# A change to a kernel

A Trainium2 kernel in raw Bass. Each change is traced through the code before it is run; then its result is given, and at the end why.

## The inputs

From the reference program:

~~~python
D_MODEL = 1024
BATCH = 1
SEQ = 256
DEPTH = 2
GRID_W = 64
CTX_LEN = 256
HEAD_DIM = 64
ROPE_THETA = 10000.0
Q_BLOCK = 128
EPS = 1e-6
B_WIDTH = D_MODEL // 4
B_GROUPS = 4
B_GROUP_DIM = B_WIDTH // B_GROUPS
POOL_WINDOWS = (2, 4, 8, 16)
A_WIDTH = D_MODEL - B_WIDTH
A_Q_HEADS = A_WIDTH // HEAD_DIM
A_KV_HEADS = A_Q_HEADS // 3
A_GROUP = A_Q_HEADS // A_KV_HEADS
A_KV_WIDTH = A_KV_HEADS * HEAD_DIM
A_IN_WIDTH = A_WIDTH + 2 * A_KV_WIDTH + B_WIDTH
D_CH = D_MODEL // 4
C_QK_DIM = HEAD_DIM
C_V_DIM = 2 * HEAD_DIM
C_WIDTH = D_MODEL - D_CH
C_HEADS = C_WIDTH // C_V_DIM
CONV_WIDTH = 31
C_IN_WIDTH = 3 * C_WIDTH + 2 * D_CH
FFN_HIDDEN = -(-8 * D_MODEL // (3 * 256)) * 256
ALPHA = (2.0 * DEPTH) ** 0.25
BETA = (8.0 * DEPTH) ** -0.25
F32 = jnp.float32
N_MEM = 256
N_MIXERS = 2
D_MIX = D_MODEL
ML_HEADS = 4
ML_HEAD_DIM = 192
ML_WIDTH = ML_HEADS * ML_HEAD_DIM
ML_CHUNK = 64
RG_WIDTH = 768
RG_BLOCKS = 8
RG_BLOCK_DIM = RG_WIDTH // RG_BLOCKS
RG_CONV = 4
RG_C = 8.0
def setup_inputs(seed=0):
    out = dict(first_inputs(seed))
    for name, value in second_inputs(seed + 1).items():
        if name != "x":
            out[name + "_2"] = value
    return out
def setup_inputs(seed=0):
    import zlib
    import numpy as np
    out = dict(_drawn_inputs(seed))
    spreads = {}
    factors = {'ab_q_gain': 8.0,
     'ab_k_gain': 8.0,
     'ab_pool_scale': 8.0,
     'cd_lambda_q1': 4.581,
     'cd_lambda_k1': 8.0,
     'cd_lambda_q2': 8.0,
     'cd_lambda_k2': 8.0,
     'cd_subln_gain': 8.0,
     'cd_conv_b': 8.0,
     'cd_conv_ln_g': 8.0,
     'cd_conv_ln_b': 8.0,
     'ada_b': 4.349,
     'mlstm_norm_g_2': 8.0,
     'rglru_conv_b_2': 7.358,
     'rglru_b_a_2': 22.698,
     'rglru_b_x_2': 8.0,
     'ln1_b_2': 3.363,
     'peer_w_q_2': 7.512,
     'peer_subkeys_2': 7.503,
     'peer_u_2': 8.0,
     'peer_v_2': 7.542,
     'ln2_b_2': 3.558}
    for name, (base, spread) in spreads.items():
        noise = np.random.default_rng([zlib.crc32(name.encode()), seed]).standard_normal(out[name].shape)
        drawn = base * np.exp(spread * noise) if base else spread * noise
        out[name] = __import__('jax').numpy.asarray(drawn.astype(out[name].dtype))
    for name, factor in factors.items():
        out[name] = (out[name] * factor).astype(out[name].dtype)
    return out
~~~

## The kernel

This version passes the check below. Parts that the changes do not touch are left out, as marked.

~~~python
import math
from contextlib import ExitStack
import numpy as np
import concourse.bass as bass
from concourse import mybir
ALU = mybir.AluOpType
ACT = mybir.ActivationFunctionType
F32 = mybir.dt.float32
F32R = mybir.dt.float32r
BF16 = mybir.dt.bfloat16
U32 = mybir.dt.uint32
AX_X = mybir.AxisListType.X
P = 128
D = 1024
T = 256
KD = D // P
DEPTH = 2
HD = 64
# ... lines 19 to 28 left out
RB = 96
NRB = 8
RG_C = 8.0
MH = 4
MDH = 192
# ... lines 34 to 37 left out
ROOT_MIN = 2.0 ** -115
R = 6
SPLIT = 3
QUARTER = D // 4
PHASES = 3
CTX, LAT = 0, 1
Q_ORDER = [0, 3, 1, 4, 2, 5, 6, 9, 7, 10, 8, 11]
def const_layout():
    at, off = {}, 0
# ... lines 47 to 49 left out
        at[name] = (off, off + n)
# ... lines 51 to 53 left out
    at, off = {}, 0
# ... lines 55 to 61 left out
        at[name] = (off, off + n)
# ... lines 63 to 86 left out
HALVES = [slice(0, HD), slice(HD, P)]
# ... lines 88 to 107 left out
READ, WRITE = 12, 16
# ... lines 109 to 111 left out
    blocks, at = [], ADA_FIRST[l]
    for n in range(n_products):
        blocks.append((f"project{l}", tensor, 1, n))
        for _ in range(ADA_AFTER[l][n]):
# ... lines 116 to 119 left out
    runs, at = [], ADA_BESIDE_FIRST[l]
    for n in ADA_BESIDE[l]:
        for _ in range(n):
# ... lines 123 to 139 left out
    return range(*done)
WEIGHTS = [("ada0", "ada0", 2 * KD, 0)] + project_weights(0, "ab_in", 12) + beside_weights(0) + [
# ... lines 142 to 148 stand in the diff
    return weight_blocks(tensor) + (QUERIES if tensor.startswith("peer") else 0)
def weight_blocks(tensor):
    return TILES[tensor.rstrip("01")]
def first_block(stage):
    total = 0
    for name, tensor, n, *_ in WEIGHTS:
        if name == stage:
            return total
        total += blocks_of(tensor, n)
    raise KeyError(stage)
# ... lines 159 to 170 left out
def split_before(stage):
    total = 0
    for name, tensor, n, *lo in WEIGHTS:
        if name == stage:
            return total
        if tensor in ("cd_in",):
            total += lo[0] in split_tiles(int(name[-1]))
# ... lines 178 to 184 stand in the diff
    def __init__(self, eng, sem):
        self.eng, self.sem, self.n = eng, sem, 0
# ... lines 187 to 192 left out
        self.at = 0
    def steps(self, eng, n, unit, step, phases=2):
        per = math.lcm(R // math.gcd(R, unit), phases)
        if self.at == 0 and n > per:
            self.steps(eng, per, unit, step, phases)
            self.steps(eng, n - per, unit, lambda i, par, b: step(i + per, par, b), phases)
            return
        turns = n // per
        if turns < 2:
            turns = 0
        base = self.at
        def blocks(k, it):
            out = []
            for b in range(unit):
                s = base + k * unit + b
                out.append((s % R, s // R + it * (per * unit // R), s + it * (per * unit), s % SPLIT))
            return out
        if turns:
            with eng.Fori(0, turns) as it:
                for k in range(per):
                    step(it * per + k, k % phases, blocks(k, it))
        for i in range(turns * per, n):
            step(i, i % phases, blocks(i, 0))
        self.at += n * unit
def program(nc, a, out, spread_rows):
    ctx = ExitStack()
    with ctx:
        def sb(name, shape, dt=F32):
            return ctx.enter_context(nc.sbuf_tensor(name, shape, dt))
        def sem(name):
            return ctx.enter_context(nc.semaphore(name))
        C_AT, C_N = const_layout()
# ... lines 225 to 235 left out
        cols = sb("cols", [P, 128])
        neg_lam = sb("neg_lam", [P, 1])
        eps_col = sb("eps_col", [P, 3])
# ... lines 239 to 241 left out
        h_split = sb("h_split", [P, PHASES, 2, T], F32R)
        ps = ctx.enter_context(nc.psum_tensor("ps", [P, 8, 512], F32))
        wide = ps[:, 0:4, :].rearrange("p b (c n) -> p (b c) n", c=2)
        wide_from = {0: wide, 4: ps[:, 4:8, :].rearrange("p b (c n) -> p (b c) n", c=2)}
        pair = ps[:, 4:6, :]
        single = ps[:, 6:8, :]
        def const(name, rows=P, lo_row=0):
            lo, hi = C_AT[name]
# ... lines 250 to 262 left out
        PROJ, MIXED, WORK = 0, 13312, 18432
        proj = part(PROJ, 26, 512)
        mixed = part(MIXED, 10, 512)
# ... lines 266 to 276 left out
        probs = part(WORK, 2, 2, 512)
        probsT = part(WORK + 2048, 2, 1024)
# ... lines 279 to 340 left out
        s_ready, m_ready, e_ready, d_ready, t_ready, pt_first, pt_second, o_ready, o_out = (sem(n) for n in (
# ... lines 342 to 346 left out
        tile_high, tile_low = sem("tile_high"), sem("tile_low")
# ... lines 348 to 354 left out
        m_cast, m_weight, m_mask, m_score, m_st, m_sum, m_head = (sem(n) for n in (
            "m_broadcast", "m_weights", "m_masked", "m_scores", "m_weighted", "m_summed", "m_divided"))
# ... lines 357 to 362 stand in the diff
                "query_kept", "keys_scored", "best_of_half", "candidates_ready", "places_ready", "picked_products",
                "picks_shifted", "picks_exp", "picks_ready", "picks_turned", "picks_kept"))
# ... lines 365 to 372 left out
        rooted = sem("rooted")
# ... lines 374 to 409 left out
        def enter(eng, name):
            for e in "pavg":
                n = stages_of(e, name)
                if n:
                    eng.wait_ge(stage[e], n)
        def units_of(l):
            units = []
            if l == 0:
                for s in (CTX, LAT):
                    nk = T if s == CTX else 2 * T
                    for j in range(6):
                        kv = Q_ORDER[2 * j] // 3 // 2
                        assert [Q_ORDER[2 * j + half] // 3 for half in range(2)] == [2 * kv, 2 * kv + 1]
                        for r in range(2):
                            at = s * T + r * P
                            units.append(dict(
                                nk=nk, diff=False, q=[proj[rows, j, at:at + P] for rows in HALVES],
# ... lines 427 to 429 left out
            elif l == 1:
                for h in range(6):
                    for r in range(2):
                        units.append(dict(
                            nk=2 * T, diff=True, q=[proj[rows, h, r * P:(r + 1) * P] for rows in HALVES],
# ... lines 435 to 437 left out
            else:
                for j in range(2):
                    for r in range(2):
                        units.append(dict(
                            nk=T, diff=False, q=[proj[rows, 24 + j, r * P:(r + 1) * P] for rows in HALVES],
# ... lines 443 to 445 left out
                            out=mixed[:, (6 if l == 2 else 8) + j, r * P:(r + 1) * P]))
# ... lines 447 to 459 stand in the diff
        def rg_tiles():
            return [proj[0:RB, 0:8, T:2 * T], proj[0:RB, 8:16, T:2 * T], proj[0:RB, 16:24, 0:T],
                    proj[0:RB, 16:24, T:2 * T], mixed[0:RB, 0:8, T:2 * T]]
# ... lines 463 to 466 left out
        def _(sp):
            lo, hi = C_AT["pick"]
# ... lines 469 to 496 left out
            def stream_peer(l):
# ... lines 498 to 501 left out
                def pair(j, b):
# ... lines 503 to 612 left out
        def _(pe):
            place = RingPlace()
            n_out = [0, 0]
            n_unit, n_ln, n_hid, n_mean, n_back, n_split, n_tile = [0], [0], [0], [0], [0], [0], [0]
            mm = nc.tensor.matmul
            def leave():
                pe.drain().then_inc(stage["p"], 1)
            def wait_filled(blk):
                slot, turn, _, _ = blk
                pe.wait_ge(filled[slot], (turn + 1) * 16)
            def hold_clock(bank, n):
                for _ in range(n):
                    mm(ps[:, bank, 0:T], const("ident"), consts[:, 0:T], start=True, stop=True)
# ... lines 626 to 639 left out
            def ada(l):
                pe.wait_ge(cond_loaded, 16 * 2)
                pe.wait_ge(silu_done, 1)
                def turn(n):
                    pe.wait_ge(ada_rows, 6 * l + n + 1)
                    if n >= 2:
                        pe.wait_ge(ada_out, 6 * l + n - 1)
                    for c in range(2):
                        at = (n % 2) * QUARTER + c * P
                        last = mm(pair[:, n % 2, 8 * c:8 * (c + 1)], ada_row[:, at:at + P], const("pick"),
                                  start=True, stop=True)
                    last.then_inc(ada_turned, 1)
# ... lines 652 to 698 left out
            def project_split(l):
# ... lines 700 to 719 left out
                tiles = len(project_tiles(l))
# ... lines 721 to 742 left out
            def project_early(l):
                tiles = project_tiles(l)
# ... lines 745 to 828 left out
            def attend(l):
                units = units_of(l)
                if l == 0:
                    hold_clock(7, 5)
# ... lines 833 to 864 stand in the diff
                        pe.wait_ge(o_out, base + i)
                    chunks = u["nk"] // P
# ... lines 867 to 873 stand in the diff
                def norm_sums(v):
                    for h in range(MH):
# ... lines 876 to 881 left out
                def later_memory(m, b):
                    wait_filled(b)
                    pe.wait_ge(e_ready, base + 4)
# ... lines 885 to 899 left out
                if l == 2:
# ... lines 901 to 911 left out
                    pe.wait_ge(e_ready, base + 3)
# ... lines 913 to 923 left out
                    pe.wait_ge(mn_v, 4)
                    residual()
# ... lines 926 to 931 stand in the diff
                        place.steps(pe, 1, 1, lambda _, par, b: (wait_filled(b[0]), ada_block(m // (6 * KD), m // KD % 6, m % KD, b[0])))
                scores(0)
# ... lines 934 to 941 stand in the diff
                    piece = piece_beside(l, i - 2)
# ... lines 943 to 945 left out
                        beside(i)
# ... lines 947 to 960 stand in the diff
            def residual():
                for r in range(2):
                    for k in range(KD):
                        mm(ps[:, 2 * r + k // 4, (k % 4) * P:(k % 4 + 1) * P], x[:, LAT, k, r * P:(r + 1) * P], const("alpha"),
                           start=(k % 4 == 0), stop=False, skip_group_check=True)
# ... lines 966 to 983 left out
            def out_project(name, tiles, between={}):
                base = split_before(name)
                def one(i, par, b):
# ... lines 987 to 992 left out
                    last = accumulate(i, rhs, b[0], rows, i == len(tiles) - 1, sums_at(name))
                    last.then_inc(block_used, 1)
                for i in range(len(tiles)):
                    place.steps(pe, 1, 1, lambda _, par, b: one(i, par, b))
# ... lines 997 to 1004 stand in the diff
                    if i == 0:
                        wait_filled(b)
                        for r in range(2):
                            for c in range(2):
                                last = mm(ps[:, 2 * r + c, :], tile[:, r * P:(r + 1) * P], ring[0:rows, b[0], c * 512:(c + 1) * 512],
                                          start=False, stop=False, skip_group_check=True)
                        last.then_inc(block_used, 1)
                    else:
# ... lines 1013 to 1020 stand in the diff
                n = token_norm_of(name)
                to = wide_from[sums_at(name)]
                if name in ("hidden01", "out11", "hidden11"):
                    hold_clock(7, 7)
# ... lines 1025 to 1317 left out
            for l in (2, 3):
# ... lines 1319 to 1330 left out
                    project(res, PROJECT_MEMORY)
                leave()
# ... lines 1333 to 1339 stand in the diff
            def parts(b):
                for blk in b:
# ... lines 1342 to 1361 left out
        def _(act):
            place = RingPlace()
            n_unit, n_hid, n_sq, n_follow, n_x = [0], [0], [0], [0], [0]
            f = nc.scalar.activation
            def leave():
                act.drain().then_inc(stage["a"], 1)
# ... lines 1368 to 1383 left out
            def project_split(l):
                tiles, splits, first = project_tiles(l), split_tiles(l), first_block(f"project{l}")
# ... lines 1386 to 1389 left out
                for n, (j, _, nt, _) in enumerate(tiles):
                    act.wait_ge(block_used, first + n + 1)
                    f(proj[:, j, 0:nt], pair[:, n % 2, 0:nt], ACT.Copy).then_inc(tile_out[n % 2], 1)
# ... lines 1393 to 1398 left out
            def project_rglru():
                r, i_, a_, th = rg_tiles()[1:5]
# ... lines 1401 to 1413 left out
                act.wait_ge(rg_v, 1)
                f(cols[0:RB, 16:24], cols[0:RB, 8:16], ACT.Exp, scale=-1.0).then_inc(rg_a, 1)
# ... lines 1416 to 1420 left out
                sigmoids(12, 16).then_inc(rg_a, 1)
                act.wait_ge(rg_a, 2)
                act.wait_ge(rg_v, 2)
                decays(0, 4).then_inc(rg_decayed, 1)
# ... lines 1425 to 1438 stand in the diff
                splits = split_tiles(l) if l in (1,) else []
                def high(n):
                    place.at = product_block(l, n)
                    slot, turn, _, _ = ring_block(product_block(l, n))
                    act.wait_ge(filled[slot], (turn + 1) * 16)
                    if splits.index(n) >= SPLIT:
                        act.wait_ge(block_used, product_block(l, splits[splits.index(n) - SPLIT]) + 1)
                    f(w_split[:, split_place(l, n), 0, :], ring[:, slot, :], ACT.Copy).then_inc(w_high, 1)
                if splits:
                    high(1)
                    for k in range(KD):
                        act.wait_ge(mod_ready if l else lat_ready, k + 1)
                        f(x_split[:, 0, k, :], hT[:, k, T:2 * T], ACT.Copy).then_inc(x_high, 1)
                    n_x[0] += 1
                    high(2)
                for n, (j, _, nt, _) in enumerate(project_tiles(l)):
                    act.wait_ge(block_used, product_block(l, n) + 1)
                    f(proj[:, j, 0:nt], pair[:, n % 2, 0:nt], ACT.Copy).then_inc(early_out, 1)
                    if n + SPLIT in splits:
                        high(n + SPLIT)
                    if l == 0 and n < len(ROPE[0]):
# ... lines 1460 to 1462 left out
                        f(work[:, (n % 2) * 512:(n % 2 + 1) * 512], proj[:, j, :], ACT.Square).then_inc(squared, 1)
# ... lines 1464 to 1469 left out
                    if l == 1 and n == GLU - 1:
                        act.wait_ge(early_out, len(project_tiles(0)) + GLU)
                        f(glu_gate, proj[:, 20:22, 0:T], ACT.Sigmoid).then_inc(conv_a, 1)
# ... lines 1473 to 1481 left out
                if l == 0:
                    n_sq[0] += len(ROPE[0])
                    act.wait_ge(lam_sum, 1)
                    f(cols[:, 38:40], cols[:, 36:38], ACT.Exp).then_inc(lam_exp, 1)
# ... lines 1486 to 1491 left out
            def keep_ada(l, n, done):
                act.wait_ge(block_used, done)
                f(ada_row[:, (n % 2) * QUARTER:(n % 2 + 1) * QUARTER], ada_sum(l, n), ACT.Copy).then_inc(ada_rows, 1)
            def root(dst, src, eps):
                f(dst, src, ACT.Sqrt, bias=eps_col[0:dst.shape[0], eps:eps + 1]).then_inc(rooted, 1)
# ... lines 1497 to 1504 left out
            def attend(l):
                units = units_of(l)
# ... lines 1507 to 1512 left out
                def exps(i):
                    act.wait_ge(m_ready, base + i + 1)
                    if base + i >= 2:
# ... lines 1516 to 1522 stand in the diff
                def turned(i):
                    u = units[i]
                    act.wait_ge(t_ready, base + i + 1)
                    if base + i >= 2:
                        act.wait_ge(o_ready, base + i - 1)
                    half = 0 if u["diff"] else 1
                    f(probsT[:, i % 2, half * 512:half * 512 + u["nk"]], pair[:, half, 0:u["nk"]], ACT.Copy)\
# ... lines 1530 to 1536 stand in the diff
                n = len(units)
                if l == 2:
                    exps(0)
                    exps(1)
                    turned(0)
                    act.wait_ge(mn_v, 1)
                    f(norm_squares, mixed[:, 0:6, 0:T], ACT.Square).then_inc(mn_a, 1)
# ... lines 1544 to 1553 left out
                    heads(2)
                    turned(3)
                    keep_later(1)
# ... lines 1557 to 1562 stand in the diff
                exps(0)
                for i in range(n):
# ... lines 1565 to 1599 left out
            def token_norm(name, l, k12, split):
# ... lines 1601 to 1603 left out
                if split:
                    act.wait_ge(token_x, token_x_before(n + 1))
                    act.wait_ge(token_xa, token_x_before(n + 1))
                    for k in range(KD):
                        f(x_split[:, 0, k, :], x[:, LAT, k, :], ACT.Copy).then_inc(x_high, 1)
# ... lines 1609 to 1621 left out
            def input_highs(used):
                if used:
                    act.wait_ge(block_used, used)
                for k in range(KD):
                    act.wait_ge(h2_ready, KD * n_follow[0] + k + 1)
                    f(x_split[:, 0, k, :], h2[:, k, :], ACT.Copy).then_inc(x_high, 1)
                n_follow[0] += 1
                n_x[0] += 1
            def high_of(b, lag, rows=P):
                slot, turn, seq, w = b
# ... lines 1632 to 1637 stand in the diff
                    tile, rows = tiles[i]
                    place.steps(act, 1, 1, lambda _, par, b: high_of(b[0], SPLIT - 1, rows))
                    f(h_split[0:rows, i % PHASES, 0, :], tile, ACT.Copy).then_inc(tile_high, 1)
# ... lines 1641 to 1660 left out
            def keep_rows(name):
                for i in range(4):
                    if i < 3:
                        act.wait_ge(bank_ready, banks_ready_before(name) + i + 1)
                    else:
                        act.wait_ge(block_used, first_block(name) + blocks_in(name))
                    f(by_token[:, i // 2, (i % 2) * 512:(i % 2 + 1) * 512], ps[:, i, :], ACT.Copy).then_inc(rows_kept, 1)
# ... lines 1668 to 1803 left out
            for l in (2, 3):
                enter(act, f"project{l}")
                if l == 2:
                    first_highs("project2")
                    act.wait_ge(gates_v, 1)
                    f(work[0:MH, 768:1024], work[0:MH, 512:768], ACT.Exp, scale=-1.0).then_inc(gates_a, 1)
# ... lines 1810 to 1818 left out
                if l == 2:
                    enter(act, "mlstm")
                    for h in range(MH):
# ... lines 1822 to 1825 left out
                        for c in range(2):
                            at = (2 * (h % 2) + c) * T
                            f(work[:, at:at + T], pair[:, h % 2, 0:T], ACT.Exp, scale=-1.0,
                              bias=cols[:, c * MH + h:c * MH + h + 1]).then_inc(m_weight, 1)
                        f(work[:, 1024 + (h % 2) * T:1024 + (h % 2 + 1) * T], pair[:, h % 2, T:2 * T],
                          ACT.Exp).then_inc(m_weight, 1)
                    leave()
# ... lines 1833 to 1839 stand in the diff
        @block.vector
        def _(dve):
            chain = Chain(dve, chain_v)
            place = RingPlace()
            n_unit, n_follow, n_hid, n_sq, n_root, n_tile = [0], [0], [0], [0], [0], [0]
            v = nc.vector
            def leave():
                dve.drain().then_inc(stage["v"], 1)
            def inverse_root(t):
                n_root[0] += 1
                dve.wait_ge(rooted, n_root[0])
                chain(v.reciprocal(t, t))
            def head_norms():
# ... lines 1853 to 1855 left out
                dve.wait_ge(rooted, n_root[0])
                v.reciprocal(sub_columns, sub_columns).then_inc(sub_inverse, 1)
# ... lines 1858 to 1863 left out
            def rotate(l, i):
# ... lines 1865 to 1871 left out
                v.tensor_tensor(t, t, s, ALU.add).then_inc(roped, 1)
            def project_early(l):
# ... lines 1874 to 1876 left out
                def low(n):
                    slot = ring_block(product_block(l, n))[0]
                    dve.wait_ge(w_high, split_before(f"project{l}") + splits.index(n) + 1)
                    w = split_place(l, n)
                    v.tensor_tensor(w_split[:, w, 1, :], ring[:, slot, :], w_split[:, w, 0, :].bitcast(F32),
                                    ALU.subtract).then_inc(w_low, 1)
# ... lines 1883 to 1948 left out
            def attend(l):
                units = units_of(l)
                enter(dve, f"attend{l}")
                base = n_unit[0]
# ... lines 1953 to 1959 stand in the diff
                    b = 4 * (i % 2)
                    dve.wait_ge(e_ready, base + i + 1)
                    chain(v.reciprocal(cols[:, 24 + b:26 + b], cols[:, 16 + b:18 + b]))
                    one, two = (probs[:, i % 2, half, 0:units[i]["nk"]] for half in range(2))
                    if units[i]["diff"]:
                        v.tensor_scalar(cols[:, 26 + b:27 + b], cols[:, 25 + b:26 + b], neg_lam[:, 0:1], None, ALU.mult)
                        chain(v.tensor_scalar(one, one, cols[:, 24 + b:25 + b], None, ALU.mult))
                        last = v.scalar_tensor_tensor(one, two, cols[:, 26 + b:27 + b], one, ALU.mult, ALU.add)
                    else:
                        v.tensor_scalar(one, one, cols[:, 24 + b:25 + b], None, ALU.mult)
                        last = v.tensor_scalar(two, two, cols[:, 25 + b:26 + b], None, ALU.mult)
                    last.then_inc(d_ready, 1)
                def turned(i):
                    u = units[i]
# ... lines 1974 to 1980 stand in the diff
                        for rows, t in m_tiles(h, 0):
                            last = v.tensor_tensor(mixed[rows, t, 0:T], mixed[rows, t, 0:T], norm_means[rows, h, :],
                                                   ALU.subtract)
                    last.then_inc(mn_v, 1)
                def scaled(h):
                    dve.wait_ge(rooted, n_root[0] + 1 + h // 2)
# ... lines 1987 to 1993 left out
                if l == 2:
# ... lines 1995 to 2013 left out
                    for t in range(6):
                        v.scalar_tensor_tensor(mixed[:, t, 0:T], mixed[:, t, 0:T], param("mnorm", t),
                                               proj[:, 18 + t, 0:T], ALU.mult, ALU.mult)
                    n_unit[0] += n
# ... lines 2018 to 2023 stand in the diff
                    divided(i)
                    if i and not units[i - 1]["diff"]:
                        turned(i - 1)
# ... lines 2027 to 2034 stand in the diff
                    piece = piece_beside(l, i)
# ... lines 2036 to 2058 left out
            def gated_sum(name):
# ... lines 2060 to 2065 left out
                for k in range(KD):
                    complete(name, k)
                    v.scalar_tensor_tensor(res[:, k, :], wide_from[sums_at(name)][:, k, :], mod[:, l, part_ * KD + k, j:j + 1],
                                           x[:, s, k, :], ALU.mult, ALU.add).then_inc(res_ready, 1)
# ... lines 2070 to 2127 left out
            def out_lows(name, tiles, lo=1, hi=None):
                place.at = first_block(name) + lo
                base = split_before(name)
                for i in range(lo, hi or len(tiles)):
                    tile, rows = tiles[i]
                    place.steps(dve, 1, 1, lambda _, par, b: low_of(b[0], base + i, rows))
                    dve.wait_ge(tile_high, n_tile[0] + i)
                    v.tensor_tensor(h_split[0:rows, i % PHASES, 1, :], tile, h_split[0:rows, i % PHASES, 0, :].bitcast(F32),
                                    ALU.subtract).then_inc(tile_low, 1)
                if hi is None:
                    n_tile[0] += len(tiles) - 1
# ... lines 2139 to 2154 left out
            def hidden(name, n, unit, between):
                base, w_base = n_hid[0], split_before(name) - first_block(name)
                def low(b):
                    low_of(b, b[2] + (w_base + 1))
# ... lines 2159 to 2224 left out
            def mlstm():
# ... lines 2226 to 2234 left out
                def divided(h):
                    dve.wait_ge(m_sum, h + 1)
                    dve.wait_ge(m_weight, 3 * h + 3)
                    floor = work[:, 1024 + (h % 2) * T:1024 + (h % 2 + 1) * T]
                    den = wide[:, 4 * (h % 2) + 3, :]
                    chain(v.tensor_tensor(floor, den, floor, ALU.max))
                    chain(v.scalar_tensor_tensor(floor, den, -1.0, floor, ALU.mult, ALU.max))
                    chain(v.reciprocal(floor, floor))
                    (_, ta), (half, tb) = m_tiles(h, 0)
                    v.tensor_tensor(mixed[:, ta, 0:T], wide[:, 4 * (h % 2) + 2, :], floor, ALU.mult)
                    v.tensor_tensor(mixed[half, tb, 0:T], single[half, h % 2, 0:T], floor[half, :], ALU.mult)\
                        .then_inc(m_head, 1)
# ... lines 2247 to 2252 left out
            def rglru():
# ... lines 2254 to 2256 left out
                xc, r, i_, a_, th = rg_tiles()
# ... lines 2258 to 2261 left out
                for lo in (0, NRB // 2):
                    hi = lo + NRB // 2
                    for par in range(2):
                        dve.wait_ge(tile_out[par], n - (NRB - hi) // 2)
# ... lines 2266 to 2277 left out
                last.then_inc(rg_v, 1)
                dve.wait_ge(rg_v, 1)
                leave()
                dve.wait_ge(rg_a, 1)
# ... lines 2282 to 2284 left out
                v.tensor_scalar(cols[0:RB, 24:32], cols[0:RB, 48:56], -RG_C, None, ALU.mult)
                v.tensor_scalar(cols[0:RB, 32:40], cols[0:RB, 48:56], RG_C, None, ALU.mult).then_inc(rg_v, 1)
                dve.wait_ge(rg_a, 2)
# ... lines 2288 to 2311 stand in the diff
                base, first, w_base = PH * lb, first_block(name), split_before(name)
                low = low_of
                def top16(batch, low_between):
                    for wait, values, _, scores, _ in batch:
# ... lines 2316 to 2530 left out
            for l in (2, 3):
# ... lines 2532 to 2534 left out
                else:
# ... lines 2536 to 2542 stand in the diff
def constants():
    at, n = const_layout()
    c = np.zeros((P, n), np.float32)
    def put(name, value):
        lo, hi = at[name]
# ... lines 2548 to 2559 left out
        axis, half, i = (f % HD) // 32, (f % 32) // 16, f % 16
# ... lines 2561 to 2570 left out
    for g, w in enumerate(WINDOWS):
        lo, hi = np.clip(pos - w // 2, 0, T), np.clip(pos + (w - 1 - w // 2) + 1, 0, T)
# ... lines 2573 to 2580 left out
    rows = np.zeros((MH, MH, P))
    for h in range(MH):
        rows[h, h] = 1.0
    put("head_rows", rows)
    return c
def columns(v, width=P):
# ... lines 2587 to 2591 left out
def by_row(w, rows=P):
    return w.reshape(-1, rows, w.shape[1])
def turned(x):
    return x.T.reshape(-1, P, x.shape[0]).transpose(1, 0, 2)
def mlstm_order():
    a_ = [np.arange(h * MDH, h * MDH + P) for h in range(MH)]
    return np.concatenate(a_ + [np.arange(h * MDH + P, (h + 1) * MDH) for h in range(MH)])
def lay_out(i):
    a = {}
    a["consts"] = constants()
    at, n = param_layout()
    prm = np.zeros((P, n), np.float32)
    def put(name, value):
        lo, hi = at[name]
# ... lines 2606 to 2618 left out
        lo = (g % 2) * 64
# ... lines 2620 to 2652 left out
    heads = np.concatenate([np.arange(h * HD, (h + 1) * HD) for h in Q_ORDER])
# ... lines 2654 to 2686 left out
~~~

## The check

Each version is built for the chip and then run in the instruction-level simulator with its race detector on. The run must end, and the outputs must be finite and agree with the reference within bounds. A version can fail by a data race, a semaphore race, a deadlock, NaN or inf, wrong values, a read of memory that it has not written, or a refusal by the build. The simulator fills memory that was never written with NaN and refuses most reads of bytes that still belong to an earlier tile.

## Change 1, to the kernel above

~~~diff
--- before.py
+++ after.py
@@ -142,7 +142,7 @@
            ("out00", "ab_out", 8), ("out01", "ab_out", 8), ("hidden00", "ffn0", 0), ("hidden01", "ffn0", 0)] + project_weights(1, "cd_in", 22) + beside_weights(1) + [("out11", "cd_out", 8), ("hidden11", "ffn1", 0),
            ("project2", "ml_in", 26), ("project2", "kv0", 4), ("attend2", "kv1", 4), ("out21", "ml_out", 8), ("hidden2", "peer0", 0),
            ("project3", "rg_in_r", 16), ("project3", "rg_in_q", 2),
-           ("out31", "rg_out_q", 2), ("out31", "rg_out_r", NRB), ("hidden3", "peer1", 0)]
+           ("out31", "rg_out_r", NRB), ("out31", "rg_out_q", 2), ("hidden3", "peer1", 0)]
 def blocks_of(tensor, n):
     if n:
         return n
@@ -178,7 +178,7 @@
         if tensor == "ml_in":
             total += len(split_tiles(2))
         if name.startswith("out"):
-            total += n - (tensor != "rg_out_r")
+            total += n - (tensor != "rg_out_q")
         total += 0 if n else weight_blocks(tensor) - (len(PLAIN) if tensor.startswith("peer") else 0)
     raise KeyError(stage)
 class Chain:
@@ -357,6 +357,7 @@
         mn_v, mn_p, mn_a = sem("mnorm_v"), sem("mnorm_p"), sem("mnorm_a")
         rg_v, rg_a, rg_p = sem("rglru_v"), sem("rglru_a"), sem("rglru_p")
         rg_half = sem("rglru_half_of_r")
+        rg_mixed = sem("rglru_halves_mixed")
         rg_decayed = sem("rglru_decays")
         q_kept, k_score, k_best, k_cand, k_place, k_product, k_shift, k_exp, k_pick, k_turn, k_keep = (
             sem(n) for n in (
@@ -447,13 +448,17 @@
             return units
         def first_heads(l):
             return 24 if l == 1 else sum(len(units_of(m)) for m in range(l) if m != 1)
-        def scores_at(i, nk):
+        def scores_at(l, i, nk):
+            if l == 3:
+                return ps[:, 5:7, 0:nk]
             return ps[:, 2 * (i % 2):2 * (i % 2) + 2, 0:nk]
+        def turned_at(l, half, lo, hi):
+            return ps[:, 4, half * T + lo:half * T + hi] if l == 3 else pair[:, half, lo:hi]
         def out_tiles(l, n):
             lo = n * T if l == 0 else 0
             if l < 3:
                 return [(mixed[:, k, lo:lo + T], P) for k in range(KD)]
-            return [(mixed[:, k, 0:T], P) for k in (8, 9)] + [(mixed[0:RB, k, 0:T], RB) for k in range(NRB)]
+            return [(mixed[0:RB, k, 0:T], RB) for k in range(NRB)] + [(mixed[:, k, 0:T], P) for k in (8, 9)]
         def m_tiles(h, first):
             half = slice((h % 2) * HD, (h % 2 + 1) * HD)
             return [(slice(0, P), first + h), (half, first + 4 + h // 2)]
@@ -833,32 +838,33 @@
                 if l == 2:
                     pe.wait_ge(m_head, 3)
                     hold_clock(4, 8)
-                if l == 3:
-                    hold_clock(3, 10)
                 enter(pe, f"attend{l}")
                 base, firsts = n_unit[0], first_heads(l)
                 def scores(i):
                     u = units[i]
-                    if base + i >= 2:
+                    if l == 3:
+                        pe.wait_ge(e_ready, base + i)
+                    elif base + i >= 2:
                         pe.wait_ge(e_ready, base + i - 1)
                     for r in range(2):
-                        last = mm(scores_at(i, u["nk"])[:, r, :], u["q"][r], u["k"][r], start=True, stop=True)
+                        last = mm(scores_at(l, i, u["nk"])[:, r, :], u["q"][r], u["k"][r], start=True, stop=True)
                     last.then_inc(s_ready, 1)
                 def turn(i):
                     u = units[i]
                     pe.wait_ge(d_ready, base + i + 1)
                     if base + i:
-                        pe.wait_ge(pt_second, base + i)
+                        pe.wait_ge(pt_second, base + (0 if l == 3 else i))
                     if not u["diff"] and firsts + i:
                         pe.wait_ge(pt_first, firsts + i)
                     for half in range(1 if u["diff"] else 2):
                         for c in range(u["nk"] // P):
-                            last = nc.tensor.transpose(pair[:, half, c * P:(c + 1) * P],
+                            last = nc.tensor.transpose(turned_at(l, half, c * P, (c + 1) * P),
                                                        probs[:, i % 2, half, c * P:(c + 1) * P], const("ident"))
                     last.then_inc(t_ready, 1)
                 def heads(i):
                     u = units[i]
-                    pe.wait_ge(pt_second, base + i + 1)
+                    if l < 3:
+                        pe.wait_ge(pt_second, base + i + 1)
                     if not u["diff"]:
                         pe.wait_ge(pt_first, firsts + i + 1)
                     if base + i:
@@ -867,7 +873,7 @@
                     for c in range(chunks):
                         for half in range(1 if u["diff"] else 2):
                             rows = slice(0, P) if u["diff"] else HALVES[half]
-                            last = mm(ps[rows, 6, (i % 2) * P:(i % 2 + 1) * P], u["v"](c, half),
+                            last = mm(ps[rows, 6 + l // 3, (i % 2) * P:(i % 2 + 1) * P], u["v"](c, half),
                                       probsT[:, i % 2, half * 512 + c * P:half * 512 + (c + 1) * P],
                                       start=(c == 0), stop=(c == chunks - 1))
                     last.then_inc(o_ready, 1)
@@ -926,6 +932,19 @@
                     n_unit[0] += n
                     leave()
                     return
+                if l == 3:
+                    scores(0)
+                    residual()
+                    pe.wait_ge(rg_mixed, 1)
+                    for i in range(n):
+                        turn(i)
+                        if i + 1 < n:
+                            scores(i + 1)
+                        out_blocks("out31", out_tiles(3, LAT), i, i + 1)
+                        heads(i)
+                    n_unit[0] += n
+                    leave()
+                    return
                 def beside(i):
                     at = ADA_BESIDE_FIRST[l] + sum(ADA_BESIDE[l][:i])
                     for m in range(at, at + ADA_BESIDE[l][i]):
@@ -934,8 +953,8 @@
                 scores(1)
                 if l < 2:
                     beside(0)
-                if l != 1:
-                    hold_clock(5, 3 if l == 0 else 5)
+                if l == 0:
+                    hold_clock(5, 3)
                 for i in range(n):
                     if i + 2 < n:
                         scores(i + 2)
@@ -947,14 +966,11 @@
                     if i:
                         heads(i - 1)
                     turn(i)
-                if l == 3:
-                    residual()
                 for i in (n - 2, n - 1):
                     piece = piece_beside(l, i)
                     if piece is not None:
                         ada_turn(piece // 6, piece % 6)
-                if l < 2:
-                    hold_clock(0, 4 if l == 0 else 3)
+                hold_clock(0, 4 if l == 0 else 3)
                 heads(n - 1)
                 n_unit[0] += n
                 leave()
@@ -997,8 +1013,7 @@
                     if i in between:
                         between[i]()
                 n_tile[0] += len(tiles) - 1
-            def out_tokens(name, tiles):
-                enter(pe, name)
+            def out_blocks(name, tiles, lo, hi):
                 base = split_before(name)
                 def one(i, b):
                     tile, rows = tiles[i]
@@ -1013,8 +1028,11 @@
                         pe.wait_ge(w_low, base + i)
                         pe.wait_ge(tile_low, n_tile[0] + i)
                         token_rows(i % PHASES, b, False, i == len(tiles) - 1, rows)
-                for i in range(len(tiles)):
+                for i in range(lo, hi):
                     place.steps(pe, 1, 1, lambda _, par, b: one(i, b[0]))
+            def out_tokens(name, tiles, lo=0):
+                enter(pe, name)
+                out_blocks(name, tiles, lo, len(tiles))
                 n_tile[0] += len(tiles) - 1
                 turn_tokens(name, token_rows_at["out"])
             def turn_tokens(name, scaled):
@@ -1333,7 +1351,7 @@
                 if l == 2:
                     mlstm()
                 attend(l)
-                out_tokens(f"out{l}{LAT}", out_tiles(l, LAT))
+                out_tokens(f"out{l}{LAT}", out_tiles(l, LAT), 4 if l == 3 else 0)
                 peer(l)
         def hidden_steps(eng, place, name, n, unit, part_of, make, between):
             place.at = first_block(name) + SPLIT
@@ -1425,14 +1443,14 @@
                 project("project3", PROJECT[3][3:4], PROJ, 12)
                 decays(4, 8).then_inc(rg_decayed, 1)
                 project("project3", PROJECT[3][4:5], PROJ, 14)
+                for half in range(2):
+                    act.wait_ge(rg_v, 3 + half)
+                    f(r[:, 4 * half:4 * half + 4, :], r[:, 4 * half:4 * half + 4, :], ACT.Sqrt).then_inc(rooted, 1)
                 n = sum(run[1] for run in PROJECT[2] + PROJECT_MEMORY + PROJECT[3][0:5]) // 2
                 for par in range(2):
                     act.wait_ge(tile_out[par], n)
                 f(proj[0:RB, 0:NRB, 0:T], proj[0:RB, 0:NRB, 0:T], ACT.Gelu).then_inc(rg_a, 1)
                 project("project3", PROJECT[3][5:6], PROJ, 16)
-                for half in range(2):
-                    act.wait_ge(rg_v, 3 + half)
-                    f(r[:, 4 * half:4 * half + 4, :], r[:, 4 * half:4 * half + 4, :], ACT.Sqrt).then_inc(rooted, 1)
             def project_early(l):
                 if l:
                     enter(act, f"project{l}")
@@ -1516,7 +1534,7 @@
                         act.wait_ge(t_ready, base + i - 1)
                     b = 4 * (i % 2)
                     for r in range(2):
-                        last = f(probs[:, i % 2, r, 0:units[i]["nk"]], scores_at(i, units[i]["nk"])[:, r, :], ACT.Exp,
+                        last = f(probs[:, i % 2, r, 0:units[i]["nk"]], scores_at(l, i, units[i]["nk"])[:, r, :], ACT.Exp,
                                  bias=cols[:, 8 + b + r:9 + b + r], scale=HD ** -0.5,
                                  accum_out=cols[:, 16 + b + r:17 + b + r])
                     last.then_inc(e_ready, 1)
@@ -1530,7 +1548,7 @@
                         .then_inc(pt_second, 1)
                 def heads(i):
                     act.wait_ge(o_ready, base + i + 1)
-                    f(units[i]["out"], ps[:, 6, (i % 2) * P:(i % 2 + 1) * P], ACT.Copy).then_inc(o_out, 1)
+                    f(units[i]["out"], ps[:, 6 + l // 3, (i % 2) * P:(i % 2 + 1) * P], ACT.Copy).then_inc(o_out, 1)
                 def keep_later(m):
                     act.wait_ge(block_used, first_block("attend2") + m + 1)
                     f(later_kv[:, m, :], ps[:, (1, 2, 3, 7)[m], 0:T], ACT.Copy).then_inc(later_kept, 1)
@@ -1557,6 +1575,27 @@
                     heads(3)
                     keep_later(2)
                     keep_later(3)
+                    n_unit[0] += n
+                    leave()
+                    return
+                if l == 3:
+                    f(cols[:, 32:33], eps_col[:, 0:1], ACT.Exp)
+                    out_weight_high(1)
+                    out_weight_high(2)
+                    exps(0)
+                    out_tile_high(1)
+                    exps(1)
+                    out_weight_high(3)
+                    out_tile_high(2)
+                    heads(0)
+                    exps(2)
+                    out_tile_high(3)
+                    heads(1)
+                    exps(3)
+                    heads(2)
+                    out_weight_high(4)
+                    out_tile_high(4)
+                    heads(3)
                     n_unit[0] += n
                     leave()
                     return
@@ -1632,6 +1671,12 @@
                 act.wait_ge(filled[slot], (turn + 1) * 16)
                 act.wait_ge(block_used, seq - lag)
                 f(w_split[0:rows, w, 0, :], ring[0:rows, slot, :], ACT.Copy).then_inc(w_high, 1)
+            def out_weight_high(i):
+                place.at = first_block("out31") + i
+                place.steps(act, 1, 1, lambda _, par, b: high_of(b[0], SPLIT - 1, RB))
+            def out_tile_high(i):
+                act.wait_ge(rg_mixed, i // 4 + 1)
+                f(h_split[0:RB, i % PHASES, 0, :], mixed[0:RB, i, 0:T], ACT.Copy).then_inc(tile_high, 1)
             def out_highs(name, tiles, lo=1, hi=None):
                 place.at = first_block(name) + lo
                 for i in range(lo, hi or len(tiles)):
@@ -1833,7 +1878,7 @@
                 attend(l)
                 enter(act, f"out{l}{LAT}")
                 load_root()
-                out_highs(f"out{l}{LAT}", out_tiles(l, LAT))
+                out_highs(f"out{l}{LAT}", out_tiles(l, LAT), 5 if l == 3 else 1)
                 ahead(l, 1)
                 token_norm(f"out{l}{LAT}", l, 1, True)
                 peer(l)
@@ -1953,7 +1998,7 @@
                 def maxima(i):
                     b = 4 * (i % 2)
                     dve.wait_ge(s_ready, base + i + 1)
-                    chain(v.tensor_reduce(cols[:, b:b + 2], scores_at(i, units[i]["nk"]), AX_X, ALU.max))
+                    chain(v.tensor_reduce(cols[:, b:b + 2], scores_at(l, i, units[i]["nk"]), AX_X, ALU.max))
                     v.tensor_scalar(cols[:, 8 + b:10 + b], cols[:, b:b + 2], -HD ** -0.5, None,
                                     ALU.mult).then_inc(m_ready, 1)
                 def divided(i):
@@ -1974,7 +2019,11 @@
                     dve.wait_ge(t_ready, base + i + 1)
                     if base + i >= 2:
                         dve.wait_ge(o_ready, base + i - 1)
-                    v.tensor_copy(probsT[:, i % 2, 0:u["nk"]], pair[:, 0, 0:u["nk"]]).then_inc(pt_first, 1)
+                    if l == 3:
+                        v.tensor_copy(probsT[:, i % 2, :].rearrange("p (h n) -> p h n", h=2)[:, :, 0:T],
+                                      ps[:, 4, :].rearrange("p (h n) -> p h n", h=2)).then_inc(pt_first, 1)
+                    else:
+                        v.tensor_copy(probsT[:, i % 2, 0:u["nk"]], pair[:, 0, 0:u["nk"]]).then_inc(pt_first, 1)
                 def centre():
                     dve.wait_ge(mn_p, 1)
                     for h in range(MH):
@@ -2018,6 +2067,29 @@
                     leave()
                     return
                 maxima(0)
+                if l == 3:
+                    def low(i):
+                        out_lows("out31", out_tiles(3, LAT), i, i + 1)
+                    rglru_product(0)
+                    divided(0)
+                    turned(0)
+                    maxima(1)
+                    rglru_product(1)
+                    divided(1)
+                    low(1)
+                    turned(1)
+                    maxima(2)
+                    low(2)
+                    divided(2)
+                    turned(2)
+                    maxima(3)
+                    low(3)
+                    divided(3)
+                    turned(3)
+                    low(4)
+                    n_unit[0] += n
+                    leave()
+                    return
                 for i in range(n):
                     if i + 1 < n:
                         maxima(i + 1)
@@ -2027,8 +2099,6 @@
                     piece = piece_beside(l, i - 2)
                     if piece is not None:
                         biased(piece // 6, piece % 6)
-                    if l == 3:
-                        rglru_scans(i)
                 if not units[n - 1]["diff"]:
                     turned(n - 1)
                 for i in (n - 2, n - 1):
@@ -2288,24 +2358,23 @@
                 chain(v.tensor_tensor(i_, i_, xc, ALU.mult))
                 for half in range(2):
                     dve.wait_ge(rg_decayed, half + 1)
-                    rh, th_h = r[:, 4 * half:4 * half + 4, :], th[:, 4 * half:4 * half + 4, :]
-                    chain(v.tensor_scalar(rh, th_h, 1.0, None, ALU.add))
-                    chain(v.reciprocal(rh, rh))
-                    chain(v.scalar_tensor_tensor(rh, th_h, 2.0, rh, ALU.mult, ALU.mult))
-                    v.tensor_scalar(rh, rh, ROOT_MIN, None, ALU.max).then_inc(rg_v, 1)
-            def rglru_scans(i):
-                xc, r, i_, a_, th = rg_tiles()
-                if i % 2 == 0:
+                    at = slice(4 * half, 4 * half + 4)
+                    chain(v.tensor_tensor(r[:, at, :], a_[:, at, :], a_[:, at, :], ALU.mult))
+                    chain(v.scalar_tensor_tensor(r[:, at, :], r[:, at, :], 1.0, th[:, at, :], ALU.add, ALU.mult))
+                    v.tensor_scalar(r[:, at, :], r[:, at, :], ROOT_MIN, None, ALU.max).then_inc(rg_v, 1)
+                for half in range(2):
+                    at = slice(4 * half, 4 * half + 4)
                     n_root[0] += 1
                     dve.wait_ge(rooted, n_root[0])
-                    half = slice(2 * i, 2 * i + 4)
-                    chain(v.tensor_tensor(i_[:, half, :], i_[:, half, :], r[:, half, :], ALU.mult))
-                for g in (2 * i, 2 * i + 1):
-                    last = v.tensor_tensor_scan(xc[:, g, :], a_[:, g, :], i_[:, g, :], 0.0, ALU.mult, ALU.add)
-                if i == 3:
+                    chain(v.tensor_tensor(i_[:, at, :], i_[:, at, :], r[:, at, :], ALU.mult))
+                    for g in range(4 * half, 4 * half + 4):
+                        last = v.tensor_tensor_scan(xc[:, g, :], a_[:, g, :], i_[:, g, :], 0.0, ALU.mult, ALU.add)
                     chain(last)
-                    dve.wait_ge(rg_a, 3)
-                    v.tensor_tensor(mixed[0:RB, 0:NRB, 0:T], xc, proj[0:RB, 0:NRB, 0:T], ALU.mult)
+            def rglru_product(half):
+                at = slice(4 * half, 4 * half + 4)
+                dve.wait_ge(rg_a, 3)
+                v.tensor_tensor(mixed[0:RB, at, 0:T], rg_tiles()[0][:, at, :], proj[0:RB, at, 0:T], ALU.mult)\
+                    .then_inc(rg_mixed, 1)
             def peer(l):
                 name = f"hidden{l}"
                 lb = l - 2
@@ -2536,7 +2605,7 @@
                     rglru()
                 attend(l)
                 enter(dve, f"out{l}{LAT}")
-                out_lows(f"out{l}{LAT}", out_tiles(l, LAT))
+                out_lows(f"out{l}{LAT}", out_tiles(l, LAT), 5 if l == 3 else 1)
                 token_norm(f"out{l}{LAT}", l, 1, True)
                 early_low(l, 1)
                 peer(l)
~~~

### Trace

1. The hunks in order.
- WEIGHTS: `rg_out_r` (8 blocks) now precedes `rg_out_q` (2); `split_before` moves the exemption to `rg_out_q`.
- New semaphore `rg_mixed`.
- `scores_at` for l=3: PSUM banks 5 and 6. `turned_at` for l=3: bank 4. `out_tiles(3)` reordered, RG tiles first.
- PE `attend`: l=3 waits on `e_ready`, `pt_second` altered; heads go to bank 7; new l=3 path with `out_blocks` 0..3; `out_tokens` resumes at 4.
- ACT: the `Sqrt` moves ahead of `Gelu`; new l=3 path with `out_weight_high`, `out_tile_high`; `out_highs` from 5.
- DVE: `turned` copies both halves of bank 4; new l=3 path; `rglru` gets a new formula and the scans; `rglru_product`; `out_lows` from 5.

2. `split_before`. Before: q gives 2-1, r gives 8-0, total 9. After: r gives 8-1, q gives 2-0, total 9. `split_before("out31")` returns at the first entry of that name, unchanged. The counts hold.

3. Banks for l=3. `residual()` writes banks 0..3; scores 5, 6; transposes bank 4, `half*T + c*P` with nk=256 ends at 512; heads `6 + 3//3` = 7. All disjoint.

4. Bank reuse. n=4. `scores(i)` waits `e_ready >= base+i`, so exps(i-1) is done; exps waited on `m_ready`, so maxima(i-1) is done too. `turn(i)` waits `pt_first >= firsts+i`, the DVE copy of bank 4 for unit i-1. PE `heads(i)` waits `o_out >= base+i`. ACT no longer calls `turned`, so `pt_second` stays at base: `turn` waits base+0, PE `heads` skips it. l=3 is the last attend. `first_heads(3)` sums l=0 and l=2 units, 24+4=28, which matches the DVE increments. `probsT[:, i%2]` rewrite: DVE waits `o_ready >= base+i-1`. These close.

5. Does the interleave block? Let F = `first_block("out31")`. `high_of` waits `block_used >= seq-2`: weight_high(1) needs F-1, (2) needs F, (3) needs F+1, (4) needs F+2. At l=2 the `kv1` blocks are used in attend2 and l=3 has none, so F is reached before attend3.
ACT order: wh1, wh2, exps0, th1 (needs `rg_mixed` 1), exps1, wh3, th2, heads0, exps2, th3, heads1, exps3, heads2, wh4, th4, heads3.
DVE: maxima0, product0 (`rg_a` 3, from the Gelu before attend), divided0, turned0, maxima1, product1, divided1, low1, turned1.
PE: scores0, residual, `rg_mixed` 1, turn0, scores1, block0 (F+1), heads0, turn1 (needs divided1, which needs exps1, which needs maxima1 after scores1). Then scores2 needs exps1; block1 needs low1, which needs wh1, th1: done. heads1 needs `pt_first` from turned1 and `o_out` from ACT heads0, behind wh3 (F+1, met) and th2. turn2 needs divided2, behind maxima2 and low2 (th2), and exps2. scores3 needs exps2; block2 needs low2; heads2 needs ACT heads1. turn3 needs divided3: maxima3, low3 (wh3, th3), exps3. block3, heads3 need ACT heads2. low4 needs wh4, th4. No cycle in the printed lines. `low_of` is left out.

6. `h_split` phases. th1, th2, th3 write phases 1, 2, 0; th4 writes phase 1 again, last read by PE block1, which raises `block_used` to F+2 (the increment inside `token_rows` is left out). th4 follows wh4, whose wait is `block_used >= seq-2` = F+2. Closed by that wait. wh4 slot `s % 3` equals that of block1, same wait. DVE low1 read of phase 1 precedes block1 via `tile_low`. For i=5 in `out_highs`, F+3 covers block2.

7. First use of phases 1, 2, 0 and `w_split` in attend3. Earlier readers belong to hidden2 or project3, with `enter` at the stage; the ACT head of `attend` (1507 to 1512) is left out. wh1 waits only F-1, so that wait alone does not cover the last project3 block; whether it reads a `w_split` slot is not printed. In the old order `enter(out31)` stood before these writes; now it is the attend entry.

8. `mixed[0:RB, at, 0:T]`. PE block0 reads tile 0 after `pe.wait_ge(rg_mixed, 1)`. ACT th1..3 wait 1, th4 waits 2. Tiles 5..7 follow `enter`. DVE low(i) reads `tile`, its own write, after `tile_high`, which follows `rg_mixed`. Attention output goes to tiles 8, 9, consumed last, after `enter(out31)`. Ordered throughout.

9. `rglru_product` reads `xc` after `chain(last)` of the scans, and the gelu output after `rg_a` 3. `th` is `mixed[..., T:2T]`, a different range from the product's output.

10. The new formula. Old: 2·th/(1+th). With th = tanh(-log a) = (1-a²)/(1+a²), 1+th = 2/(1+a²), so the old value is 1-a². New: (a²+1)·th = 1-a². Equal under that reading; `decays` is left out, but the constants -RG_C and +RG_C fit a = exp(-8rs), th = tanh(8rs). `a_` is read after `rg_decayed`, which `decays` increments on its last instruction. Overwriting `r` follows the same wait as before.

11. Moved `Sqrt`. ACT waits `rg_v` 3 and 4; DVE raises these after `rg_decayed` 1 and 2, both issued earlier on ACT. DVE does not need the later Gelu or project 16. `rooted` counts: two increments, two `n_root` steps, same order. Lines 2532 to 2536 of DVE are left out; `rglru` appears after them. Scans write `xc` in `proj[.., 0:8, T:2T]`, Gelu touches `0:T`: disjoint.

12. The dummy `f(cols[:, 32:33], eps_col[:, 0:1], ACT.Exp)`. `cols[0:RB, 32:40]` was written by DVE (then `rg_v` 2) and is presumably the scale read by ACT in `decays`. The DVE write is ordered through `act.wait_ge(rg_v, 2)`. The ACT reads precede `act.drain()` in `leave` of project3, and were waited on by DVE via `rg_decayed`. No later reader is printed. This write-after-read closes on the drain.

13. `cols` 24..31: `divided` writes 24..29 on DVE, formerly ACT-read scales in `decays`, all finished before attend. `probs` and `probsT` lie in WORK; `divided(i)` waits `e_ready`; exps(i) waits `t_ready >= base+i-1`. Unchanged waits cover unit i-2.

14. `residual()` at the start of attend3 writes banks 0..3 after `enter(pe, "attend3")`, which waits the stage counters of all engines. `x[:, LAT]` is from the previous layer. `start=(k%4==0)` per bank, then block0 accumulates with `start=False`; no other first matmul hits banks 0..3, since scores left them. `place.at` on PE advances 4 in attend and 6 after; ACT and DVE set `place.at` explicitly. `n_tile` is bumped once, in the final call with `hi` None.

15. Legality. The DVE copy reads one PSUM operand, shape [128, 2, 256], into `probsT` at h·512 + 0..255, the columns PE `heads` reads (`half*512 + c*P`). `scores_at` spans two banks for the reduce as before.

16. Weighing. No printed line yields a fault. The riskiest access is th4 rewriting `h_split` phase 1, closed by the `block_used` wait of `out_weight_high(4)` just ahead; next are the early `w_split` writes behind the attend entry. Residual risk lies in left-out stage counting. The version is expected to pass.

Verdict before the run: it passes the check (chance of passing: 77 in 100).

### Result

The version passed the check.

## Why change 1 passed

A near version failed with a data race:

~~~text
PsumBankConflict: PSUM bank conflict (core 0): PE WRITE(ps) and the earlier PE WRITE(ps) both use PSUM bank 5, partitions 0-31, and nothing orders them: the earlier instruction is PE instruction #12686 and engine PE is only synchronized with PE instructions through #12685. PSUM collision: two Tensor Engine matmuls from different row tiles (stationary operands at SBUF partitions 0 and 64, tiling mode 64x128) write the same PSUM bank quadrant (partitions 0-127 and 0-127) without ordering. The PE array runs different row tiles of one tiling mode concurrently; on trn2 this is NRT error 1004 (PSUM_COLLISION) at 4 or more fp32 columns per matmul and silently wrong sums at 1-2 columns.
[cut]
~~~

From that version to this one (the hunks that bear on the fault; 7 others are left out):

~~~diff
--- before.py
+++ after.py
@@ -451,5 +451,5 @@
         def scores_at(l, i, nk):
             if l == 3:
-                return ps[:, 5 + 2 * (i % 2), :].rearrange("p (r n) -> p r n", r=2)
+                return ps[:, 5:7, 0:nk]
             return ps[:, 2 * (i % 2):2 * (i % 2) + 2, 0:nk]
         def turned_at(l, half, lo, hi):
@@ -843,5 +843,7 @@
                 def scores(i):
                     u = units[i]
-                    if base + i >= 2:
+                    if l == 3:
+                        pe.wait_ge(e_ready, base + i)
+                    elif base + i >= 2:
                         pe.wait_ge(e_ready, base + i - 1)
                     for r in range(2):
@@ -871,5 +874,5 @@
                         for half in range(1 if u["diff"] else 2):
                             rows = slice(0, P) if u["diff"] else HALVES[half]
-                            last = mm(ps[rows, 6, (i % 2) * P:(i % 2 + 1) * P], u["v"](c, half),
+                            last = mm(ps[rows, 6 + l // 3, (i % 2) * P:(i % 2 + 1) * P], u["v"](c, half),
                                       probsT[:, i % 2, half * 512 + c * P:half * 512 + (c + 1) * P],
                                       start=(c == 0), stop=(c == chunks - 1))
~~~

The tightest place is the loop `for r in range(2)` in PE `scores`. Its stationary operands `u["q"][r]` are `proj[rows, 24 + j, ...] for rows in HALVES`, at SBUF partitions 0 and 64: two row tiles, with no wait between the two matmuls. The Trainium skill, "PSUM — Partial Sum Buffer", states that writes from different row tiles of one tiling mode into one bank and quadrant collide, with error 1004 from 4 fp32 columns up. The message agrees.

The near version returned `ps[:, 5 + 2 * (i % 2), :].rearrange("p (r n) -> p r n", r=2)`, so both halves, 256 columns each, fell into bank 5 for even i. The message names bank 5, stationary operands at partitions 0 and 64, and PE instruction #12686 as unordered; of the lines that differ, only the two matmuls of `scores(i)` with even i wrote bank 5, and the message does not say which i.

This version returns `ps[:, 5:7, 0:nk]`: r=0 in bank 5, r=1 in bank 6. The other layers were protected the same way, one bank per r. All four units now share that bank pair, so `pe.wait_ge(e_ready, base + i)` holds `scores(i)` until `exps(i - 1)` has read it, and the heads move to bank `6 + l // 3` = 7. The pass is a simulator result; the chip is not run.

The trace in hindsight. The bank map of step 3 and the `e_ready` wait of step 4 decided it, but no step asked why the two score matmuls need separate banks; step 16 ranked `h_split` phase 1 riskiest and missed the row-tile rule. Step 13 is false in "`divided` writes 24..29": with `diff=False` it writes columns 24, 25, 28 and 29. Step 5 is false in "block3, heads3 need ACT heads2": only heads3 waits on `o_out`, while block3 needs low3. Step 11 names lines 2532 to 2536 as left out, but only 2532 to 2534 are; `else:` and `rglru()` are printed. Steps 5, 6, 7 and 11 rested on left-out lines; step 10 guessed `decays`; step 12 guessed the reader of `cols[0:RB, 32:40]` and an unprinted drain. The simulator pass settles, for the check, the early `w_split` writes, the stage counting and the new formula.

To carry over. When a change packs matmul outputs into fewer PSUM banks, check the start partitions of the stationary operands: matmuls from different row tiles of one tiling mode with no wait or explicit drain between them must not write the same bank and quadrant. When alternating banks become one set, recount the wait that guards its reuse.
